# A change to a kernel

A Trainium2 kernel in Tile for eight cores. Each change is traced through the code before it is run; then its result is given, and at the end why.

## The inputs

From the reference program:

~~~python
D_MODEL = 1024
BATCH = 1
SEQ = 512
DEPTH = 1
D_MIX = D_MODEL
D_ATTN = D_MIX // 2
N_ATTN_HEADS = 8
HEAD_DIM = D_ATTN // N_ATTN_HEADS
D_CONV = D_MIX - D_ATTN
CONV_WIDTH = 31
Q_BLOCK = 128
D_IN_PROJ = 3 * D_ATTN + N_ATTN_HEADS + 2 * D_CONV
N_KEYS = 128
N_EXPERTS = N_KEYS * N_KEYS
PEER_HEADS = 8
PEER_QUERY_DIM = 256
PEER_HALF = PEER_QUERY_DIM // 2
PEER_TOPK = 16
PEER_CHUNK = 128
D_PLE = 256
EPS = 1e-6
LN_EPS = 1e-5
kernel_name = "hymba_fox_conformer_peer_layer"
_drawn_inputs = setup_float32
def setup_float32(seed: int = 0) -> dict:
    key = jax.random.key(0)
    ks = jax.random.split(key, 24)
    f32 = jnp.float32
    nrm = lambda k, shape, sc: jax.random.normal(k, shape, f32) * sc
    gain = lambda k, shape: 1.0 + 0.05 * jax.random.normal(k, shape, f32)
    L = DEPTH
    return {
        "x": nrm(ks[0], (BATCH, SEQ, D_MODEL), 1.0),
        "p": nrm(ks[1], (DEPTH, BATCH, SEQ, D_PLE), 1.0),
        "ln_mix": gain(ks[2], (L, D_MODEL)),
        "w_in": nrm(ks[3], (L, D_MODEL, D_IN_PROJ), D_MODEL ** -0.5),
        "b_fgate": 2.0 + 0.5 * jax.random.normal(ks[4], (L, N_ATTN_HEADS), f32),
        "q_norm": gain(ks[5], (L, HEAD_DIM)),
        "k_norm": gain(ks[6], (L, HEAD_DIM)),
        "conv_w": nrm(ks[7], (L, CONV_WIDTH, 1, D_CONV), CONV_WIDTH ** -0.5),
        "conv_b": nrm(ks[8], (L, D_CONV), 0.02),
        "conv_ln_g": gain(ks[9], (L, D_CONV)),
        "conv_ln_b": nrm(ks[10], (L, D_CONV), 0.02),
        "attn_out_norm": gain(ks[11], (L, D_ATTN)),
        "conv_out_norm": gain(ks[12], (L, D_CONV)),
        "w_out": nrm(ks[13], (L, D_MIX, D_MODEL), D_MIX ** -0.5),
        "ln_ffn": gain(ks[14], (L, D_MODEL)),
        "w_peer_q": nrm(ks[15], (L, D_MODEL, PEER_HEADS * PEER_QUERY_DIM), D_MODEL ** -0.5),
        "sub_keys1": nrm(ks[16], (L, N_KEYS, PEER_HALF), PEER_HALF ** -0.5),
        "sub_keys2": nrm(ks[17], (L, N_KEYS, PEER_HALF), PEER_HALF ** -0.5),
        "expert_u": nrm(ks[18], (L, N_EXPERTS, D_MODEL), D_MODEL ** -0.5),
        "expert_v": nrm(ks[19], (L, N_EXPERTS, D_MODEL), PEER_HEADS ** -0.5),
        "ln_pl": gain(ks[20], (L, D_MODEL)),
        "w_pl_gate": nrm(ks[21], (L, D_MODEL, D_MODEL), D_MODEL ** -0.5),
        "w_pl_proj": nrm(ks[22], (L, D_PLE, D_MODEL), D_PLE ** -0.5),
    }
def setup_float32(seed=0):
    import zlib
    import numpy as np
    out = dict(_drawn_inputs(seed))
    spreads = {}
    factors = {'conv_ln_b': 3.472, 'ln_pl': 8.0}
    for name, (base, spread) in spreads.items():
        noise = np.random.default_rng([zlib.crc32(name.encode()), seed]).standard_normal(out[name].shape)
        drawn = base * np.exp(spread * noise) if base else spread * noise
        out[name] = __import__('jax').numpy.asarray(drawn.astype(out[name].dtype))
    for name, factor in factors.items():
        out[name] = (out[name] * factor).astype(out[name].dtype)
    return out
def setup_inputs():
    return {k: jnp.asarray(v).astype(jnp.bfloat16) for k, v in setup_float32(0).items()}
~~~

## The kernel

This version passes the check below. Parts that the changes do not touch are left out, as marked.

~~~python
import numpy as np
import ml_dtypes
import concourse.bass as bass
import concourse.tile as tile
from concourse import mybir
F32 = mybir.dt.float32
BF = mybir.dt.bfloat16
I32 = mybir.dt.int32
AF = mybir.ActivationFunctionType
OP = mybir.AluOpType
AX = mybir.AxisListType
PSUM = bass.MemoryType.PSUM
GROUPS = [list(range(8))]
ALL = ("core_a", "core_b", "hbm")
def input_shard_spec():
    return {
        "b_fgate": (None, ALL),
        "conv_w": (None, None, None, ALL),
        "conv_b": (None, ALL),
        "expert_u": (None, ALL, None),
        "expert_v": (None, ALL, None),
    }
def bc(ap, axis, n):
    u = ap.unsqueeze(axis)
    shape = list(u.shape)
    shape[axis] = n
# ... lines 27 to 33 stand in the diff
    out = outs[0]
    ET = mybir.EngineType
    order = tc.manual_schedule(engines={ET.PE, ET.DVE, ET.Activation, ET.SP})
    order.__enter__()
    pid = G.partition_id()
    def after(inst, dep):
        tc.add_manual_dep(inst.ins, dep.ins.name,
                          mybir.DependencyInfo(mybir.DependencyClass.Sync, mybir.DependencyReason.DATA), reason="order")
        return inst
    def behind(inst, dep):
        tc.add_manual_dep(inst.ins, dep.ins.name,
                          mybir.DependencyInfo(mybir.DependencyClass.NoSync, mybir.DependencyReason.DATA), reason="order")
        return inst
    sb = tc.alloc_tile_pool(name="sb", bufs=1)
    wk = tc.alloc_tile_pool(name="wk", bufs=2)
    wk1 = tc.alloc_tile_pool(name="wk1", bufs=1)
    pa = tc.alloc_tile_pool(name="pa", bufs=4, space=PSUM)
    pb = tc.alloc_tile_pool(name="pb", bufs=4, space=PSUM)
    placed = []
    def t_(shape, dt, name, a=None, b=None):
        a, b = LIFE.get(name, (0, 5)) if a is None else (a, b)
        size = int(np.prod(shape[1:])) * (4 if dt in (F32, I32) else 2)
        size = -(-size // 64) * 64
        off = 0
        for lo, hi in sorted((lo, hi) for lo, hi, pa_, pb_ in placed if pa_ <= b and a <= pb_):
            if off + size <= lo:
                break
            off = max(off, hi)
        placed.append((off, off + size, a, b))
        return sb.tile(list(shape), dt, name=name, offset=off)
    def PA(shape=(128, 512), dt=F32):
        return pa.tile(list(shape), dt, name="pa_t", tag="pa")
    def PB(shape=(128, 512), dt=F32):
        return pb.tile(list(shape), dt, name="pb_t", tag="pb")
# ... lines 68 to 98 left out
    xTs = [t_((128, 8, 256), BF, "xT%d" % h) for h in range(2)]
    D.dma_start_transpose(xTs[0][:], x[0:256, :])
    cst = t_((128, 192), BF, "cst")
    g24 = t_((24, 128), BF, "g24")
    cwr = t_((16, 128), BF, "cwr")
    V.memset(cwr[:], 0.0)
    S.dma_start(g24[0:8, :], ins["ln_mix"][0].rearrange("(c p) -> c p", p=128))
    S.dma_start(cst[:], ca_d[:, :])
    S.dma_start(g24[8:16, :], ins["ln_ffn"][0].rearrange("(c p) -> c p", p=128))
    S.dma_start(g24[16:24, :], ins["ln_pl"][0].rearrange("(c p) -> c p", p=128))
    cw_d = ins["conv_w"][0, :, 0, :]
    S.dma_start(cwr[0:15, :], cw_d[0:30, :].rearrange("(m a) c -> m (a c)", a=2))
    S.dma_start(cwr[15:16, 0:64], cw_d[30:31, :])
    S.preload_act_table_set("natural_log_exp_and_others")
    ident = cst[:, 0:128]
    i2s = cst[:, 128:192]
    win = t_((128, 8, 321), BF, "win")
    w_in = ins["w_in"][0].rearrange("(c p) n -> p c n", p=128)
    wl = []
    with nc.allow_non_contiguous_dma(reason="one gate column"):
        wl.append(G.dma_start(win[:, :, 320:321], w_in[:, :, bass.ds(pid + 1536, 1)]))
    for n, base in enumerate([0, 512, 1024, 1544, 2056]):
        wl.append(G.dma_start(win[:, :, n * 64:(n + 1) * 64], w_in[:, :, bass.ds(pid * 64 + base, 64)]))
    xt1 = after(D.dma_start_transpose(xTs[1][:], x[256:512, :]), wl[2])
# ... lines 123 to 127 left out
    bfg = t_((128, 1), BF, "bfg")
    G.dma_start(bfg[:], ins["b_fgate"][0].partition_broadcast(128))
    qkg = t_((128, 2, 64), BF, "qkg")
    G.dma_start(qkg[:, 0, :], ins["q_norm"][0].partition_broadcast(128))
    G.dma_start(qkg[:, 1, :], ins["k_norm"][0].partition_broadcast(128))
    cft = t_(cf.shape, F32, "cft")
    G.dma_start(cft[:], cf_d[:, :])
    tri, ones_f, selm = cft[:, 0:128], cft[:, 128:256], cft[:, 256:384]
    with nc.allow_non_contiguous_dma(reason="conv bias"):
        cbias_b = t_((64, 1), BF, "cbias_b")
        G.dma_start(cbias_b[:], ins["conv_b"].rearrange("a c -> c a"))
    xo = t_((64, 1024), BF, "xo")
    po = t_((64, 256), BF, "po")
    pin = ins["p"][0, 0]
    G.dma_start(xo[:], x.rearrange("(l s) n -> l s n", s=8)[:, bass.ds(pid, 1), :])
    G.dma_start(po[:], pin.rearrange("(l s) n -> l s n", s=8)[:, bass.ds(pid, 1), :])
    UT = t_((128, 8, 2048), BF, "UT")
    eu = ins["expert_u"][0]
    k12T = t_((128, 2, 128), BF, "k12T")
    iota_i = t_((128, 4, 128), I32, "iota_i")
    G.iota(iota_i[:], [[0, 4], [1, 128]], base=0, channel_multiplier=0)
    iotam = t_((128, 128, 16), BF, "iotam")
    G.iota(iotam[:], [[1, 128], [0, 16]], base=0, channel_multiplier=0, allow_small_or_imprecise_dtypes=True)
    wq = t_((128, 8, 2048), BF, "wq")
    wq_d = ins["w_peer_q"][0].rearrange("(c p) n -> p c n", p=128)
    def warm(n):
        wps = PB((128, 512))
        for _ in range(n):
            T.matmul(wps[:], wsc[:, 0:128], wsc[:], start=True, stop=True)
# ... lines 157 to 160 left out
    warm(5)
    eps6 = t_((128, 1), F32, "eps6")
    V.memset(eps6[:], 1e-6)
    eps6x4 = t_((128, 1), F32, "eps6x4")
    V.memset(eps6x4[:], 4e-6)
    mhalf = t_((128, 1), F32, "mhalf")
    V.memset(mhalf[:], -0.5)
    one = t_((128, 1), F32, "one")
    V.memset(one[:], 1.0)
    uT = t_((128, 544), BF, "uT")
    V.memset(uT[:], 0.0)
    qkn = t_((128, 4, 2, 72), BF, "qkn")
    V.memset(qkn[:, :, 0, 64:67], 1.0)
    lf = t_((128, 2, 4), F32, "lf")
    V.memset(lf[:, 1, :], 0.0)
    gps0 = PB((128, 24), BF)
    T.transpose(gps0[:], g24[:], ident[0:24, 0:24])
    gcol = t_((128, 24), F32, "gcol")
    V.tensor_copy(gcol[:], gps0[:])
    gmix, gffn, gpl = gcol[:, 0:8], gcol[:, 8:16], gcol[:, 16:24]
    warm(3)
    cwp = PB((128, 16), BF)
    T.transpose(cwp[:], cwr[:], ident[0:16, 0:16])
    warm(5)
    xg = t_((128, 8, 512), BF, "xg")
    xsq = t_((128, 8, 512), BF, "xsq")
    ssk = t_((128, 4, 2), F32, "ssk")
    sq64 = t_((128, 64), F32, "sq64")
    rs_ps = PB((128, 4))
    def x_half(hf):
        hs = slice(hf * 256, hf * 256 + 256)
        for c in range(8):
            V.tensor_scalar(xg[:, c, hs], xTs[hf][:, c, :], gmix[:, c:c + 1], None, OP.mult)
        k = 5 + hf
        S.activation(xsq[:, 0:k, hs], xTs[hf][:, 0:k, :], AF.Square)
        V.tensor_tensor(xsq[:, k:8, hs], xTs[hf][:, k:8, :], xTs[hf][:, k:8, :], OP.mult)
    def sums(i):
        for c in range(8):
            T.matmul(rs_ps[:, i:i + 1], xsq[:, c, i * 128:(i + 1) * 128], ones_b[:, 0:1], start=(c == 0), stop=(c == 7))
    def z_mm(i):
        zp = PA((128, 321))
        for c in range(8):
            T.matmul(zp[:], xg[:, c, i * 128:(i + 1) * 128], win[:, c, :], start=(c == 0), stop=(c == 7))
        return zp
    ms = t_((128, 4), F32, "ms")
    r = t_((128, 4), F32, "r")
    nr = t_((128, 4), F32, "nr")
    epq = t_((128, 4), F32, "epq")
    fl = t_((128, 4), F32, "fl")
    fa = t_((128, 4), F32, "fa")
    eg = t_((128, 4, 64), F32, "eg")
    ud = t_((128, 4, 64), BF, "ud")
    vn = t_((128, 4, 64), BF, "vn")
    Fn = t_((128, 4), F32, "Fn")
    zps = {}
    def p_rms(h):
        hc = slice(2 * h, 2 * h + 2)
        V.tensor_scalar(ms[:, hc], rs_ps[:, hc], 1.0 / 1024, 1e-6, OP.mult, OP.add)
        V.tensor_scalar(epq[:, hc], ms[:, hc], 64e-6, None, OP.mult)
        S.activation(r[:, hc], ms[:, hc], AF.Ln)
        S.activation(r[:, hc], r[:, hc], AF.Exp, scale=-0.5)
        V.tensor_scalar(nr[:, hc], r[:, hc], -1.0, None, OP.mult)
    def p_sq(i):
        S.activation(sq64[:], zps[i][:, 0:64], AF.Square, accum_out=ssk[:, i, 0:1])
        S.activation(sq64[:], zps[i][:, 64:128], AF.Square, accum_out=ssk[:, i, 1:2])
    def p_eg(i):
        V.tensor_scalar(eg[:, i, :], zps[i][:, 256:320], nr[:, i:i + 1], 40.0, OP.mult, OP.min)
    def p_f(i):
        V.tensor_scalar(fl[:, i:i + 1], zps[i][:, 320:321], r[:, i:i + 1], bff[:, 0:1], OP.mult, OP.add)
    def p_sig(h):
        e = eg[:, 2 * h:2 * h + 2, :]
        S.activation(e, e, AF.Exp)
        S.activation(e, e, AF.Ln, bias=one[:])
        S.activation(e, e, AF.Exp, scale=-1.0)
    def p_fa():
        V.scalar_tensor_tensor(fa[:], fl[:], -1.0, fl[:], OP.mult, OP.min)
        S.activation(fa[:], fa[:], AF.Exp)
        S.activation(fa[:], fa[:], AF.Ln, bias=one[:])
        V.tensor_scalar(fl[:], fl[:], 0.0, None, OP.min)
    def p_ssk():
        V.tensor_tensor(ssk[:], ssk[:], bc(epq[:], 2, 2), OP.add)
        S.activation(ssk[:], ssk[:], AF.Ln, scale=1.0 / 64)
        S.activation(ssk[:], ssk[:], AF.Exp, scale=-0.5)
    def p_lf():
        V.tensor_tensor(lf[:, 0, :], fl[:], fa[:], OP.subtract)
        for i in range(1, 4):
            V.tensor_tensor(lf[:, 1, i:i + 1], lf[:, 1, i - 1:i], lf[:, 0, i - 1:i], OP.add)
    def p_cum():
        F_ps = PB((128, 4))
        T.matmul(F_ps[:], tri, lf[:, 0, :], start=True, stop=False)
        T.matmul(F_ps[:], ones_f, lf[:, 1, :], start=False, stop=True)
        return F_ps
    def p_u(i):
        V.scalar_tensor_tensor(ud[:, i, :], zps[i][:, 192:256], r[:, i:i + 1], eg[:, i, :], OP.mult, OP.mult)
# ... lines 255 to 271 stand in the diff
    kaT = t_((67, 512), BF, "kaT")
    def tr_qk(which, dst, eng):
        tp = PB((128, 512), BF)
        for i in range(4):
            T.transpose(tp[0:67, i * 128:(i + 1) * 128], qkn[:, i, which, 0:67], ident)
        if eng is S:
            S.activation(dst[:], tp[0:67, :], AF.Copy)
        else:
            V.tensor_copy(dst[:], tp[0:67, :])
    def tr_u(h):
        tp = PB((128, 256))
        for i in range(2):
            for a in range(2):
                T.matmul(tp[64 * a:64 * a + 64, i * 128:(i + 1) * 128], ud[:, 2 * h + i, :], ident,
                         start=(i == 0), stop=(i == 1))
        V.tensor_copy(uT[0:64, 30 + 256 * h:286 + 256 * h], tp[0:64, :])
        S.activation(uT[64:128, 29 + 256 * h:285 + 256 * h], tp[64:128, :], AF.Copy)
    ysa = t_((128, 4, 64), BF, "ysa")
    ysc = t_((128, 4, 64), BF, "ysc")
    pes = [t_((128, 512), BF, "pe%d" % i) for i in range(4)]
    pTs = [t_((128, 512), BF, "pT%d" % i) for i in range(4)]
# ... lines 293 to 312 stand in the diff
        sp = PA((128, 512))
        T.matmul(sp[:, 0:W], qaT[:, i * 128:(i + 1) * 128], kaT[:, 0:W], start=True, stop=False)
        T.matmul(sp[:, W - 128:W], ident, neg, start=False, stop=True)
        V.tensor_reduce(nm[:, i:i + 1], sp[:, 0:W], AX.X, OP.max, negate=True)
        S.activation(pes[i][:, 0:W], sp[:, 0:W], AF.Exp, bias=nm[:, i:i + 1], accum_out=sm[:, i:i + 1])
    def a_t(i):
# ... lines 319 to 328 stand in the diff
            T.matmul(op[:], pTs[i][:, kb * 128:(kb + 1) * 128], vn[:, kb, :], start=(kb == 0), stop=(kb == i))
        sps[i] = op
    def a_o(i):
        S.activation(ysa[:, i, :], sps[i][:], AF.Copy, scale=rc[:, i:i + 1])
# ... lines 333 to 339 stand in the diff
    zps[0] = z_mm(0)
    zps[1] = z_mm(1)
    warm(2)
    D.dma_start(cb[:], cb_d[:, :])
    kn = t_((128, 2, 128), BF, "kn")
    D.dma_start(kn[:, 0, :], ins["sub_keys1"][0])
    D.dma_start(kn[:, 1, :], ins["sub_keys2"][0])
    gains = t_((128, 4, 64), BF, "gains")
    for n, nm_ in enumerate(["attn_out_norm", "conv_out_norm", "conv_ln_g", "conv_ln_b"]):
        D.dma_start(gains[:, n, :], bc(ins[nm_][0].rearrange("(r c) -> r c", r=8), 1, 16))
    cit = t_((128, 2 * NC_), I32, "cit")
    D.dma_start(cit[:], ci_d[:, :])
    after(D.dma_start_transpose(UT[:, :, 0:256], eu[0:256, :]), xt1)
    wo = t_((128, 8, 1024), BF, "wo")
    w_out = ins["w_out"][0].rearrange("(k p) n -> p k n", p=128)
    for k in range(8):
# ... lines 356 to 363 stand in the diff
    S.activation(r[:, 0:2], ms[:, 0:2], AF.Ln)
    S.activation(r[:, 0:2], r[:, 0:2], AF.Exp, scale=-0.5)
    x_half(1)
    p_sq(0)
    p_sq(1)
    V.tensor_scalar(nr[:, 0:2], r[:, 0:2], -1.0, None, OP.mult)
    p_eg(0)
    p_eg(1)
    zps[2] = z_mm(2)
    sums(2)
    sums(3)
# ... lines 375 to 383 stand in the diff
    p_eg(2)
    p_eg(3)
    p_sig(1)
# ... lines 387 to 422 stand in the diff
        with tc.collective(replica_groups=GROUPS, shared_outs=[dst], sems=1, stream=stream) as cc:
            (recv,) = cc.sems
# ... lines 425 to 445 stand in the diff
    mo = t_((128, 2, 4), F32, "mo")
# ... lines 447 to 480 stand in the diff
    wsq = t_((128, 4, 64), F32, "wsq")
    wgc = t_((128, 4, 64), F32, "wgc")
    yac = t_((128, 4, 64), F32, "yac")
    yna = t_((128, 4, 64), BF, "yna")
    ync = t_((128, 4, 64), BF, "ync")
    s1 = t_((128, 4), F32, "s1")
# ... lines 487 to 511 stand in the diff
    V.tensor_tensor(ync[:], wgc[:], bc(rcv[:], 2, 64), OP.mult)
# ... lines 513 to 521 stand in the diff
        for i in range(4):
            for par in range(2):
# ... lines 524 to 531 stand in the diff
    def h_nat(k0, k1):
        for k in range(k0, k1):
            for g in range(2):
                for q in range(4):
                    T.matmul(hn_ps[32 * q:32 * q + 32, g, :], yT2[:, k, 2 * g:2 * g + 2, :].rearrange("p i j -> p (i j)"),
# ... lines 537 to 590 stand in the diff
    wp = t_((128, 2, 1024), BF, "wp")
    D.dma_start(wp[:], ins["w_pl_proj"][0].rearrange("(c p) n -> p c n", p=128))
    wg = t_((128, 8, 1024), BF, "wg")
    D.dma_start(wg[:], ins["w_pl_gate"][0].rearrange("(c p) n -> p c n", p=128))
    ha = t_((128, 16, 4, 8, 16), BF, "ha")
    def u_block(e):
        up = PA((128, 8, 64))
        for c in range(8):
            T.matmul(up[:], UT[:, c, e * 128:(e + 1) * 128], xall[:, :, c, :], start=(c == 0), stop=(c == 7))
        S.activation(ha[:, e, :, :, :], up[:].rearrange("p r (i j) -> p i r j", i=4), AF.Gelu_apprx_tanh)
    s_all = []
    for a in range(2):
        s_ps = PB((128, 2, 2, 128))
        for f in range(2):
            for rr in range(2):
                T.matmul(s_ps[:, f, rr, :], qT[:, f, a, 4 * rr:4 * rr + 4, :].rearrange("p h t -> p (h t)"),
                         k12T[:, f, :], start=True, stop=True)
        s_all.append(s_ps)
    def topk_a(a):
        spk = wk1.tile([128, 4, 128], I32, name="spk")
        V.scalar_tensor_tensor(spk[:].rearrange("p f k -> p (f k)"),
                               s_all[a][:].bitcast(I32).rearrange("p f r k -> p (f r k)"), ~127,
                               iota_i[:].rearrange("p r k -> p (r k)"), OP.bitwise_and, OP.bitwise_or)
# ... lines 614 to 625 left out
        for n, (a0, na, nb, off) in enumerate(SEGS):
            V.tensor_tensor(cand[:, :, off:off + na * nb].rearrange("p r (a b) -> p r a b", a=na),
                            bc(v12[:, 0:2, a0:a0 + na], 3, nb), bc(v12[:, 2:4, 0:nb], 2, na), OP.add)
# ... lines 629 to 632 left out
        V.scalar_tensor_tensor(candp[:].rearrange("p r k -> p (r k)"),
                               cand[:].bitcast(I32).rearrange("p r k -> p (r k)"), ~255,
                               cit[:], OP.bitwise_and, OP.bitwise_or)
# ... lines 636 to 649 left out
        V.tensor_tensor(eg2[:], kk[:], bc(kk[:, :, 0], 2, 16), OP.subtract)
# ... lines 651 to 653 left out
    def topk_b(ib, abb, eg2):
        S.activation(eg2[:], eg2[:], AF.Tanh, scale=0.5)
        val = wk.tile([128, 3, 32], BF, name="val")
        oh = wk1.tile([128, 4, 16, 16], BF, name="oh")
        V.tensor_tensor(oh[:], bc(abb[:], 2, 16), bc(iota16, 1, 4), OP.is_equal)
        den = wk.tile([128, 2, 16], F32, name="den")
        V.tensor_scalar(den[:], eg2[:], -1.0, 1.0, OP.mult, OP.add)
        oh2 = wk1.tile([128, 4, 16, 16], BF, name="oh2")
        V.tensor_tensor(oh2[:], oh[:], bc(ib[:], 3, 16), OP.mult)
        V.reciprocal(den[:], den[:])
        with nc.allow_low_precision("exact small integers"):
            V.tensor_reduce(val[:, 0:2, :].rearrange("p f (r k) -> p (f r) k", r=2), oh2[:].rearrange("p b j k -> p b k j"), AX.X, OP.add)
        V.scalar_tensor_tensor(eg2[:], eg2[:], 1.0, den[:], OP.add, OP.mult)
        zs = wk.tile([128, 2], F32, name="zs")
        V.tensor_reduce(zs[:], eg2[:], AX.X, OP.add)
        V.reciprocal(zs[:], zs[:])
        V.tensor_tensor(val[:, 2, :].rearrange("p (r k) -> p r k", r=2), eg2[:], bc(zs[:], 2, 16), OP.mult)
# ... lines 671 to 674 left out
    def g_hot(vT, ch):
        ts = slice(ch * 16, ch * 16 + 16)
        p1 = wk.tile([128, 128, 16], BF, name="p1")
        p2 = wk.tile([128, 128, 16], BF, name="p2")
        V.tensor_tensor(p2[:], iotam[:], bc(vT[:, 1, ts], 1, 128), OP.is_equal)
        V.tensor_tensor(p1[:], iotam[:], bc(vT[:, 0, ts], 1, 128), OP.is_equal)
        V.tensor_tensor(p1[:], p1[:], bc(vT[:, 2, ts], 1, 128), OP.mult)
        return p1, p2
    def g_chunk(hot, ch, gsend):
        p1, p2 = hot
        for q4 in range(4):
            gp = PB((128, 4, 128))
            for tt in range(4):
                k = q4 * 4 + tt
                T.matmul(gp[:, tt, :], p2[:, :, k], p1[:, :, k], start=True, stop=True)
            t0_ = ch * 16 + q4 * 4
            last = S.activation(gsend[:, :, :, t0_:t0_ + 4].rearrange("p c i t -> p t (c i)"), gp[:], AF.Copy)
        return last
    def g_send(a, gsend):
        gall = t_((128, 8, 16, 32), BF, "gall%d" % a)
        exch(gall[:].rearrange("p r i t -> p r (i t)"), gsend[:].rearrange("p s i t -> p s (i t)"), "e3%d" % a,
             rearrange="R p S f -> S p R f")
# ... lines 697 to 700 left out
    precv = t_((128, 4, 1024), BF, "precv")
    def v_part(j, c0, c1):
# ... lines 703 to 705 left out
        def part(e0, e1):
# ... lines 707 to 739 left out
    after(vv_loads[4], sent)
# ... lines 741 to 759 left out
    ppT = t_((128, 2, 64), BF, "ppT")
    tp = PB((128, 2, 64), BF)
    for c in range(2):
        T.transpose(tp[:, c, :], po[:, c * 128:(c + 1) * 128], ident[0:64, 0:64])
    V.tensor_copy(ppT[:], tp[:])
# ... lines 765 to 768 left out
    pph = t_((128, 2, 256), F32, "pph")
    ppp = PB((128, 2, 256))
    for c in range(2):
        for g in range(2):
            for q in range(4):
                T.matmul(ppp[32 * q:32 * q + 32, g, :], ppT[:, c, 32 * g:32 * g + 32], wp[:, c, q * 256:(q + 1) * 256],
                         start=(c == 0 and g == 0), stop=(c == 1 and g == 1))
    V.tensor_scalar(pph[:], ppp[:], 0.5, None, OP.mult)
    V.tensor_tensor(hnat[:], hnat[:], pph[:], OP.add)
    ov = out[0].rearrange("(g l r) (q n) -> g q l r n", g=2, r=8, q=4)
    tails = {}
    def tail_tiles(g):
        d = {"g": g}
        d["pTp"] = PB((128, 8, 32))
        d["pnat"] = PB((128, 256))
        d["h2T"] = t_((128, 8, 32), F32, "h2T%d" % g, 4.5, 5)
        d["h2g"] = t_((128, 8, 32), BF, "h2g%d" % g, 4.5, 5)
        d["h2s"] = t_((128, 8, 32), BF, "h2s%d" % g, 4.5, 5)
        d["h2p"] = t_((128, 256), F32, "h2p%d" % g, 4.5, 5)
        return d
    def tail_sum(d, n0, n1):
        g, sl = d["g"], slice(32 * d["g"], 32 * d["g"] + 32)
        for n in range(n0, n1):
            for i in range(2):
                j = 2 * g + i
                T.matmul(d["pTp"][:, n, i * 16:(i + 1) * 16], precv[:, j, n * 128:(n + 1) * 128],
                         selj_t[:, j, j * 16:(j + 1) * 16], start=True, stop=True)
        V.tensor_tensor(d["h2T"][:, n0:n1, :], hT[:, n0:n1, sl], d["pTp"][:, n0:n1, :], OP.add)
        S.activation(d["h2s"][:, n0:n1, :], d["h2T"][:, n0:n1, :], AF.Square)
        V.tensor_tensor(d["h2g"][:, n0:n1, :], d["h2T"][:, n0:n1, :], bc(gpl[:, n0:n1], 2, 32), OP.mult)
        for i in range(2):
            j = 2 * g + i
            for q in range(n0 // 2, n1 // 2):
                T.matmul(d["pnat"][32 * q:32 * q + 32, :], selj_t[:, j, sl], precv[:, j, q * 256:(q + 1) * 256],
                         start=(i == 0), stop=(i == 1))
    def tail_nat(d, n0, n1):
        g, pr = d["g"], slice(16 * n0, 16 * n1)
        V.tensor_tensor(d["h2p"][pr, :], hnat[pr, g, :], d["pnat"][pr, :], OP.add)
    def tail_gate(d, n0, n1):
        if n0 == 0:
            d["gps"] = PB((128, 256))
            d["ss2"] = PB((128, 1))
        for n in range(n0, n1):
            for q in range(4):
                T.matmul(d["ss2"][32 * q:32 * q + 32, :], d["h2s"][:, n, :], ones_b[:, 0:1], start=(n == 0), stop=(n == 7))
        for n in range(n0, n1):
            for q in range(4):
                T.matmul(d["gps"][32 * q:32 * q + 32, :], d["h2g"][:, n, :], wg[:, n, q * 256:(q + 1) * 256],
                         start=(n == 0), stop=(n == 7))
    def tail_out(d, engs, nat):
        g = d["g"]
        r2 = wk.tile([128, 1], F32, name="r2")
        V.tensor_scalar(r2[:], d["ss2"][:], 4.0 / 1024, 4e-6, OP.mult, OP.add)
        G.tensor_tensor(r2[:], r2[:], mhalf[:], OP.pow)
        for n0, n1 in nat:
            tail_nat(d, n0, n1)
        th = t_((128, 256), F32, "th%d" % g, 4.5, 5)
        S.activation(th[:], d["gps"][:], AF.Tanh, scale=r2[:])
        V.tensor_tensor(th[:], th[:], pph[:, g, :], OP.mult)
        osend = t_((128, 256), BF, "osend%d" % g, 4.5, 5)
        V.tensor_tensor(osend[:], th[:], d["h2p"][:], OP.add)
        oall = t_((128, 8, 256), BF, "oall%d" % g)
        exch(oall[:], osend[:], "e4%d" % g, repeat="R p f -> S p R f")
        for q in range(4):
            engs[q % len(engs)].dma_start(ov[g, q], oall[q * 32:(q + 1) * 32, :, :])
    v_tile(2)
    d0, d1 = tail_tiles(0), tail_tiles(1)
    p3 = v_part(3, 0, 512)
    p3(0, 16)
    tail_sum(d0, 0, 8)
# ... lines 839 to 846 stand in the diff
    p3(8, 16)
    tail_gate(d1, 0, 4)
    tail_nat(d1, 0, 4)
    tail_sum(d1, 4, 6)
    tail_nat(d1, 4, 6)
    tail_gate(d1, 4, 6)
    tail_sum(d1, 6, 8)
    tail_gate(d1, 6, 8)
    tail_out(d1, (D, S), ((6, 8),))
    order.__exit__(None, None, None)
    for p in (pb, pa, wk1, wk, sb):
        p.release()
~~~

## The check

Each version is built for the chip and then run in the instruction-level simulator with its race detector on. The run must end, and the outputs must be finite and agree with the reference within bounds. A version can fail by a data race, a semaphore race, a deadlock, NaN or inf, wrong values, a read of memory that it has not written, or a refusal by the build. The simulator fills memory that was never written with NaN and refuses most reads of bytes that still belong to an earlier tile. Tile gives a tile its slot at its first write; tiles of one tag take their slots in the order in which the code first writes them, while other ready work may be reordered; a deadlock over slots is found when the kernel is built.

## Change 1, to the kernel above

~~~diff
--- before.py
+++ after.py
@@ -27,7 +27,7 @@
     return u.to_broadcast(shape)
 SEGS = [(0, 1, 16, 0), (1, 1, 8, 16), (2, 2, 5, 24), (4, 4, 3, 34), (8, 8, 1, 46)]
 NC_ = 54
-LIFE = {'xm': (1, 1), 'w': (1, 1), 'wsq': (1, 1), 'wgc': (1, 1), 'yac': (1, 1), 'yna': (1, 1), 'ync': (1, 1), 's2': (1, 1), 'yT2': (1, 1), 'kn': (0, 1), 'xT0': (0, 0), 'xT1': (0, 0), 'cwr': (0, 0), 'cst': (0, 1), 'g24': (0, 0), 'gcol': (0, 5), 'nr': (0, 0), 'sq64': (0, 0), 'gmix_b': (0, 0), 'gmix': (0, 0), 'qkg': (0, 0), 'bfg': (0, 0), 'cwb': (0, 0), 'cbias_b': (0, 0), 'cbias': (0, 0), 'xT': (0, 0), 'win': (0, 0), 'xsq': (0, 0), 'zf': (0, 0), 'ms': (0, 0), 'r': (0, 0), 'sqk': (0, 0), 'ssk': (0, 0), 'epq': (0, 0), 'qkn': (0, 0), 'qt0': (0, 0), 'qkgain': (0, 0), 'vn': (0, 0), 'fl': (0, 0), 'bff': (0, 0), 'fa': (0, 0), 'lf': (0, 0), 'Fn': (0, 0), 'ag': (0, 0), 'eg': (0, 0), 'ud': (0, 0), 'qaT': (0, 0), 'kaT': (0, 0), 'uT': (0, 0), 'cwf': (0, 0), 'dw': (0, 0), 'cvT': (0, 0), 'ysend': (0, 1), 'gains': (0, 1), 'yrecv': (1, 1), 'sq': (1, 1), 'st': (1, 1), 'mo': (1, 1), 'ra': (1, 1), 'mu2': (1, 1), 'yn': (1, 1), 't0': (1, 1), 'e0': (1, 1), 'ta': (1, 1), 's2': (1, 1), 'rcv': (1, 1), 'hsq': (1, 1), 'rb': (1, 1), 'hg': (1, 1), 'wo': (0, 1), 'xo': (0, 1), 'po': (0, 4), 'wp': (2, 4), 'yT': (1, 1), 'pT2': (0, 0), 'xn': (1, 1.5), 'wq': (0, 1.5), 'UT': (0, 3), 'xall': (1, 3), 'k12T': (0, 5), 'qT': (1.5, 5), 'iotam': (0, 5), 'iota_i': (0, 5), 'cit': (0, 5), 'ha': (2, 5), 'vv': (2, 5), 'wg': (2, 5), 'precv': (3.5, 5), 'oall': (5, 5), 'h2p': (3.5, 5), 'h2T': (3.5, 5), 'h2g': (3.5, 5), 'h2s': (3.5, 5), 'r2': (3.5, 5), 'th': (3.5, 5), 'osend': (3.5, 5), 'hT': (1, 5), 'hnat': (1, 5), 'pph': (1, 5), 'xg': (0, 0), 'gsend0': (2, 4), 'gsend1': (2, 4), 'gall0': (2, 4), 'gall1': (2, 5), 'pe0': (0, 0), 'pe1': (0, 0), 'pe2': (0, 0), 'pe3': (0, 0), 'pT0': (0, 0), 'pT1': (0, 0), 'pT2_': (0, 0), 'pT3': (0, 0), 'nm': (0, 0), 'sm': (0, 0), 'rc': (0, 0), 'sqc': (1, 1), 'sqa': (1, 1), 'rv': (1, 1), 's1': (1, 1), 'ysa': (0, 1), 'ysc': (0, 1), 'yrc': (1, 1), 'yra': (1, 1), 'arrived': (1, 5), 'ppT': (4, 4), 'oall0': (4.5, 5), 'oall1': (4.5, 5)}
+LIFE = {'hgb': (1, 1.5), 'xm': (0, 1), 'w': (0, 1), 'wsq': (0, 1), 'wgc': (0, 1), 'yac': (0, 1), 'yna': (0, 1), 'ync': (0, 1), 's2': (0, 1), 'yT2': (1, 1), 'kn': (0, 1), 'xT0': (0, 0), 'xT1': (0, 0), 'cwr': (0, 0), 'cst': (0, 1), 'g24': (0, 0), 'gcol': (0, 5), 'nr': (0, 0), 'sq64': (0, 0), 'gmix_b': (0, 0), 'gmix': (0, 0), 'qkg': (0, 0), 'bfg': (0, 0), 'cwb': (0, 0), 'cbias_b': (0, 0), 'cbias': (0, 0), 'xT': (0, 0), 'win': (0, 0), 'xsq': (0, 0), 'zf': (0, 0), 'ms': (0, 0), 'r': (0, 0), 'sqk': (0, 0), 'ssk': (0, 0), 'epq': (0, 0), 'qkn': (0, 0), 'qt0': (0, 0), 'qkgain': (0, 0), 'vn': (0, 0), 'fl': (0, 0), 'bff': (0, 0), 'fa': (0, 0), 'lf': (0, 0), 'Fn': (0, 0), 'ag': (0, 0), 'eg': (0, 0), 'ud': (0, 0), 'qaT': (0, 0), 'kaT': (0, 0), 'uT': (0, 0), 'cwf': (0, 0), 'dw': (0, 0), 'cvT': (0, 0), 'ysend': (0, 1), 'gains': (0, 1), 'yrecv': (1, 1), 'sq': (1, 1), 'st': (0, 1), 'mo': (0, 1), 'ra': (0, 1), 'mu2': (0, 1), 'yn': (1, 1), 't0': (0, 1), 'e0': (0, 1), 'ta': (1, 1), 'rcv': (0, 1), 'hsq': (1, 1), 'rb': (1, 1.5), 'hg': (1, 1.5), 'wo': (0, 1), 'xo': (0, 1), 'po': (0, 4), 'wp': (2, 4), 'yT': (1, 1), 'pT2': (0, 0), 'xn': (1, 1.5), 'wq': (0, 1.5), 'UT': (0, 3), 'xall': (1, 3), 'k12T': (0, 5), 'qT': (1.5, 5), 'iotam': (0, 5), 'iota_i': (0, 5), 'cit': (0, 5), 'ha': (2, 5), 'vv': (2, 5), 'wg': (2, 5), 'precv': (3.5, 5), 'oall': (5, 5), 'h2p': (3.5, 5), 'h2T': (3.5, 5), 'h2g': (3.5, 5), 'h2s': (3.5, 5), 'r2': (3.5, 5), 'th': (3.5, 5), 'osend': (3.5, 5), 'hT': (1, 5), 'hnat': (1, 5), 'pph': (1, 5), 'xg': (0, 0), 'gsend0': (2, 4), 'gsend1': (2, 4), 'gall0': (2, 4), 'gall1': (2, 5), 'pe0': (0, 0), 'pe1': (0, 0), 'pe2': (0, 0), 'pe3': (0, 0), 'pT0': (0, 0), 'pT1': (0, 0), 'pT2_': (0, 0), 'pT3': (0, 0), 'nm': (0, 0), 'sm': (0, 0), 'rc': (0, 0), 'sqc': (0, 1), 'sqa': (0, 1), 'rv': (0, 1), 's1': (0, 1), 'ysa': (0, 1), 'ysc': (0, 1), 'yrc': (0, 1), 'yra': (0, 1), 'arrived': (1, 5), 'ppT': (4, 4), 'oall0': (4.5, 5), 'oall1': (4.5, 5)}
 def kernel(tc: tile.TileContext, ins: dict, outs: list) -> None:
     nc = tc.nc
     V, S, G, T, D = nc.vector, nc.scalar, nc.gpsimd, nc.tensor, nc.sync
@@ -255,17 +255,18 @@
     def p_q(i):
         V.scalar_tensor_tensor(qkn[:, i, 0, 0:64], zps[i][:, 0:64], ssk[:, i, 0:1], qkgain[:], OP.mult, OP.mult)
     def p_k(i):
-        if i < 2:
-            S.activation(qkn[:, i, 1, 0:64], zps[i][:, 64:128], AF.Copy, scale=ssk[:, i, 1:2])
-        else:
-            V.tensor_scalar(qkn[:, i, 1, 0:64], zps[i][:, 64:128], ssk[:, i, 1:2], None, OP.mult)
+        S.activation(qkn[:, i, 1, 0:64], zps[i][:, 64:128], AF.Copy, scale=ssk[:, i, 1:2])
     def p_v(i):
         S.activation(vn[:, i, :], zps[i][:, 128:192], AF.Copy, scale=r[:, i:i + 1])
     def p_F(F_ps):
         V.tensor_scalar(Fn[:], F_ps[:], -1.0, None, OP.mult)
+        p_q(0)
         V.tensor_copy(qkn[:, :, 1, 64], Fn[:])
+        p_q(1)
         V.tensor_tensor(Fn[:], Fn[:], qkn[:, :, 1, 64], OP.subtract)
+        p_q(2)
         V.tensor_copy(qkn[:, :, 1, 65], Fn[:])
+        p_q(3)
         V.tensor_tensor(Fn[:], Fn[:], qkn[:, :, 1, 65], OP.subtract)
         V.tensor_copy(qkn[:, :, 1, 66], Fn[:])
     qaT = t_((67, 512), BF, "qaT")
@@ -293,20 +294,21 @@
     nm = t_((128, 4), F32, "nm")
     sm = t_((128, 4), F32, "sm")
     rc = t_((128, 4), F32, "rc")
-    cvT = t_((64, 512), BF, "cvT")
+    cvT = t_((128, 512), BF, "cvT")
     dw = t_((128, 16, 64), BF, "dw")
     sps = {}
-    def conv(h, m0, m1):
-        if m0 == 0:
-            sps["c", h] = PB((64, 256))
-        for m in range(m0, m1):
-            T.matmul(sps["c", h][:], dw[:, m, :], uT[:, 2 * m + 256 * h:2 * m + 256 * h + 256], start=(m == 0), stop=(m == 15))
+    def conv(h):
+        sps["c", h] = PB((128, 256))
+        for m in range(0, 16, 2):
+            for a in range(2):
+                T.matmul(sps["c", h][64 * a:64 * a + 64, :], dw[:, m + a, :],
+                         uT[:, 2 * (m + a) + 256 * h:2 * (m + a) + 256 * h + 256], start=(m == 0), stop=(m == 14))
     def conv_out(h):
         S.activation(cvT[:, 256 * h:256 * h + 256], sps["c", h][:], AF.Identity, bias=cbias[:])
     def conv_tr():
-        tc_ = PB((128, 4, 64), BF)
+        tc_ = PB((128, 4, 64))
         for i in range(4):
-            T.transpose(tc_[:, i, :], cvT[:, i * 128:(i + 1) * 128], ident[0:64, 0:64])
+            T.matmul(tc_[:, i, :], cvT[:, i * 128:(i + 1) * 128], i2s, start=True, stop=True)
         V.tensor_copy(ysc[:], tc_[:])
     def a_s(i):
         W = (i + 1) * 128
@@ -319,10 +321,7 @@
         tp = PB((128, 512), BF)
         for kb in range(i + 1):
             T.transpose(tp[:, kb * 128:(kb + 1) * 128], pes[i][:, kb * 128:(kb + 1) * 128], ident)
-        if i == 3:
-            S.activation(pTs[i][:], tp[:], AF.Copy)
-        else:
-            V.tensor_copy(pTs[i][:, 0:(i + 1) * 128], tp[:, 0:(i + 1) * 128])
+        V.tensor_copy(pTs[i][:, 0:(i + 1) * 128], tp[:, 0:(i + 1) * 128])
     def a_v(i):
         op = PB((128, 64))
         for kb in range(i + 1):
@@ -333,7 +332,8 @@
     x_half(0)
     bff = t_((128, 1), F32, "bff")
     qkgain = t_((128, 64), F32, "qkgain")
-    cbias = t_((64, 1), F32, "cbias")
+    cbias = t_((128, 1), F32, "cbias")
+    V.memset(cbias[:], 0.0)
     V.tensor_tensor(dw[:], bc(i2s, 1, 16), bc(cwp[:], 2, 64), OP.mult)
     sums(0)
     sums(1)
@@ -356,8 +356,8 @@
         for b in range(2):
             D.dma_start(wo[:, k, b * 512:(b + 1) * 512], w_out[:, k, b * 512:(b + 1) * 512])
     wq_loads = []
-    for i in range(8):
-        for b in range(4):
+    for b in range(4):
+        for i in range(8):
             wq_loads.append(D.dma_start(wq[:, i, b * 512:(b + 1) * 512], wq_d[:, i, b * 512:(b + 1) * 512]))
     V.tensor_scalar(ms[:, 0:2], rs_ps[:, 0:2], 1.0 / 1024, 1e-6, OP.mult, OP.add)
     V.tensor_scalar(epq[:, 0:2], ms[:, 0:2], 64e-6, None, OP.mult)
@@ -375,9 +375,9 @@
     zps[3] = z_mm(3)
     warm(3)
     V.tensor_scalar(ms[:, 2:4], rs_ps[:, 2:4], 1.0 / 1024, 1e-6, OP.mult, OP.add)
+    p_sig(0)
     S.activation(r[:, 2:4], ms[:, 2:4], AF.Ln)
     S.activation(r[:, 2:4], r[:, 2:4], AF.Exp, scale=-0.5)
-    p_sig(0)
     V.tensor_copy(bff[:], bfg[:])
     V.tensor_scalar(epq[:, 2:4], ms[:, 2:4], 64e-6, None, OP.mult)
     V.tensor_scalar(nr[:, 2:4], r[:, 2:4], -1.0, None, OP.mult)
@@ -387,36 +387,30 @@
     p_u(0)
     p_u(1)
     tr_u(0)
-    warm(2)
+    warm(1)
+    for i in range(4):
+        p_f(i)
     p_u(2)
     p_u(3)
-    for i in range(4):
-        p_f(i)
     p_fa()
-    conv(0, 0, 4)
+    conv(0)
     tr_u(1)
-    conv(0, 4, 16)
+    p_lf()
+    V.tensor_copy(cbias[0:64, :], cbias_b[:])
+    conv_out(0)
+    conv(1)
     p_sq(2)
     p_sq(3)
-    p_lf()
     V.tensor_tensor(qkgain[:], qkg[:, 0, :], qkg[:, 1, :], OP.mult)
     F_ps = p_cum()
-    conv(1, 0, 16)
+    conv_out(1)
+    V.tensor_scalar(qkgain[:], qkgain[:], 0.125, None, OP.mult)
     p_ssk()
-    V.tensor_scalar(qkgain[:], qkgain[:], 0.125, None, OP.mult)
-    V.tensor_copy(cbias[:], cbias_b[:])
-    p_k(0)
-    p_k(1)
-    conv_out(0)
+    conv_tr()
+    warm(2)
+    for i in range(4):
+        p_k(i)
     p_F(F_ps)
-    p_k(2)
-    p_k(3)
-    for i in range(4):
-        p_q(i)
-    conv_out(1)
-    tr_qk(1, kaT, S)
-    conv_tr()
-    tr_qk(0, qaT, V)
     for i in range(4):
         p_v(i)
     def exch(dst, src, stream, **kw):
@@ -425,21 +419,11 @@
             inc = cc.remote_dma_broadcast_einops(dst, src, remote_sem=recv, **kw)
             cc.wait_inc(recv, inc, acquire=[dst])
     yrc = t_((128, 4, 64), BF, "yrc")
+    yra = t_((128, 4, 64), BF, "yra")
     exch(yrc[:].rearrange("p i c -> p (i c)"), ysc[:].rearrange("p i c -> p (i c)"), "e1c", rearrange="R (j S) c -> S (R j) c")
-    yra = t_((128, 4, 64), BF, "yra")
-    a_s(0)
-    a_s(1)
-    a_s(2)
-    a_t(0)
-    a_t(1)
-    hp = PA((128, 8, 64))
-    for n in range(8):
-        T.matmul(hp[:, n, :], xo[:, n * 128:(n + 1) * 128], ident[0:64, 0:64], start=(n == 0), stop=False)
-    hn_ps = PA((128, 2, 256))
-    for g in range(2):
-        for q in range(4):
-            T.matmul(hn_ps[32 * q:32 * q + 32, g, :], ident[0:64, 32 * g:32 * g + 32], xo[:, q * 256:(q + 1) * 256],
-                     start=(g == 0), stop=False)
+    tr_qk(0, qaT, S)
+    tr_qk(1, kaT, V)
+    warm(2)
     sqc = t_((128, 4, 64), F32, "sqc")
     sqa = t_((128, 4, 64), F32, "sqa")
     st = t_((128, 2, 4), F32, "st")
@@ -447,34 +431,6 @@
     rv = t_((128, 4), F32, "rv")
     mu2 = t_((128, 4), F32, "mu2")
     xm = t_((128, 4, 64), F32, "xm")
-    first = S.activation(sqc[:], yrc[:], AF.Square)
-    a_s(3)
-    V.tensor_reduce(st[:, 1, :], yrc[:], AX.X, OP.add)
-    V.tensor_reduce(st[:, 0, :], sqc[:], AX.X, OP.add)
-    V.reciprocal(rc[:], sm[:])
-    a_v(0)
-    a_t(2)
-    stp = PB((128, 2, 4))
-    T.matmul(stp[:].rearrange("p a i -> p (a i)"), selm, st[:].rearrange("p a i -> p (a i)"), start=True, stop=True)
-    a_o(0)
-    a_v(1)
-    a_t(3)
-    a_o(1)
-    V.tensor_scalar(mo[:], stp[:], 1.0 / 512, None, OP.mult)
-    a_v(2)
-    V.tensor_tensor(mu2[:], mo[:, 1, :], mo[:, 1, :], OP.mult)
-    a_v(3)
-    V.tensor_tensor(mu2[:], mo[:, 0, :], mu2[:], OP.subtract)
-    V.tensor_scalar(rv[:], mu2[:], 0.0, 1e-5, OP.max, OP.add)
-    S.activation(rv[:], rv[:], AF.Ln)
-    S.activation(rv[:], rv[:], AF.Exp, scale=-0.5)
-    a_o(2)
-    S.preload_act_table_set("gelu_apprx_tanh_and_others")
-    for i in range(4):
-        V.scalar_tensor_tensor(xm[:, i, :], yrc[:, i, :], mo[:, 1, i:i + 1], gains[:, 2, :], OP.subtract, OP.mult)
-    V.tensor_scalar(ysa[:, 3, :], sps[3][:], rc[:, 3:4], None, OP.mult)
-    exch(yra[:].rearrange("p i c -> p (i c)"), ysa[:].rearrange("p i c -> p (i c)"), "e1a", rearrange="R (j S) c -> S (R j) c")
-    warm(4)
     t0 = t_((128, 4, 64), F32, "t0")
     e0 = t_((128, 4, 64), F32, "e0")
     w = t_((128, 4, 64), F32, "w")
@@ -487,25 +443,69 @@
     s2 = t_((128, 4), F32, "s2")
     ra = t_((128, 4), F32, "ra")
     rcv = t_((128, 4), F32, "rcv")
+    a_s(3)
+    a_s(2)
+    V.tensor_reduce(st[:, 1, :], yrc[:], AX.X, OP.add)
+    S.activation(sqc[:], yrc[:], AF.Square)
+    a_s(1)
+    a_s(0)
+    V.tensor_reduce(st[:, 0, :], sqc[:], AX.X, OP.add)
+    stp = PB((128, 2, 4))
+    a_t(3)
+    T.matmul(stp[:].rearrange("p a i -> p (a i)"), selm, st[:].rearrange("p a i -> p (a i)"), start=True, stop=True)
+    V.tensor_scalar(mo[:], stp[:], 1.0 / 512, None, OP.mult)
+    V.reciprocal(rc[:], sm[:])
+    V.tensor_tensor(mu2[:], mo[:, 1, :], mo[:, 1, :], OP.mult)
+    a_v(3)
+    a_t(2)
+    V.tensor_tensor(mu2[:], mo[:, 0, :], mu2[:], OP.subtract)
+    a_v(2)
+    a_t(1)
+    V.tensor_scalar(rv[:], mu2[:], 0.0, 1e-5, OP.max, OP.add)
+    a_o(3)
+    a_v(1)
+    a_t(0)
+    a_o(2)
+    S.activation(rv[:], rv[:], AF.Ln)
+    S.activation(rv[:], rv[:], AF.Exp, scale=-0.5)
+    a_v(0)
+    a_o(1)
+    for i in range(4):
+        V.scalar_tensor_tensor(xm[:, i, :], yrc[:, i, :], mo[:, 1, i:i + 1], gains[:, 2, :], OP.subtract, OP.mult)
+    a_o(0)
+    exch(yra[:].rearrange("p i c -> p (i c)"), ysa[:].rearrange("p i c -> p (i c)"), "e1a", rearrange="R (j S) c -> S (R j) c")
+    for i in range(4):
+        V.scalar_tensor_tensor(t0[:, i, :], xm[:, i, :], rv[:, i:i + 1], gains[:, 3, :], OP.mult, OP.add)
+    hp = PA((128, 8, 64))
+    for n in range(8):
+        T.matmul(hp[:, n, :], xo[:, n * 128:(n + 1) * 128], ident[0:64, 0:64], start=(n == 0), stop=False)
+    hn_ps = PA((128, 2, 256))
+    for g in range(2):
+        for q in range(4):
+            T.matmul(hn_ps[32 * q:32 * q + 32, g, :], ident[0:64, 32 * g:32 * g + 32], xo[:, q * 256:(q + 1) * 256],
+                     start=(g == 0), stop=False)
+    tkk = PB((128, 2, 128), BF)
+    for f in range(2):
+        T.transpose(tkk[:, f, :], kn[:, f, :], ident)
+    warm(4)
+    V.tensor_scalar(e0[:], t0[:], -1.0, 40.0, OP.mult, OP.min)
+    S.activation(e0[:], e0[:], AF.Exp)
+    S.activation(e0[:], e0[:], AF.Ln, bias=one[:])
+    S.activation(e0[:], e0[:], AF.Exp, scale=-1.0)
+    V.tensor_copy(k12T[:], tkk[:])
     for h in range(2):
         hh = slice(2 * h, 2 * h + 2)
-        for i in range(2 * h, 2 * h + 2):
-            V.scalar_tensor_tensor(t0[:, i, :], xm[:, i, :], rv[:, i:i + 1], gains[:, 3, :], OP.mult, OP.add)
-        S.activation(e0[:, hh, :], t0[:, hh, :], AF.Tanh, scale=0.5)
-    for h in range(2):
-        hh = slice(2 * h, 2 * h + 2)
-        V.scalar_tensor_tensor(w[:, hh, :], e0[:, hh, :], 1.0, t0[:, hh, :], OP.add, OP.mult)
-        for i in range(2 * h, 2 * h + 2):
-            V.scalar_tensor_tensor(wsq[:, i, :], w[:, i, :], 1.0, w[:, i, :], OP.mult, OP.mult, accum_out=s2[:, i:i + 1])
-    S.preload_act_table_set("natural_log_exp_and_others")
+        V.tensor_tensor(w[:, hh, :], t0[:, hh, :], e0[:, hh, :], OP.mult)
+    for i in range(4):
+        V.scalar_tensor_tensor(wsq[:, i, :], w[:, i, :], 1.0, w[:, i, :], OP.mult, OP.mult, accum_out=s2[:, i:i + 1])
     sp2 = PB((128, 4))
     T.matmul(sp2[:], selm, s2[:], start=True, stop=True)
     V.tensor_tensor(wgc[:], w[:], bc(gains[:, 1, :], 1, 4), OP.mult)
     for i in range(4):
-        second = V.scalar_tensor_tensor(sqa[:, i, :], yra[:, i, :], 1.0, yra[:, i, :], OP.mult, OP.mult, accum_out=s1[:, i:i + 1])
-    S.activation(rcv[:], sp2[:], AF.Ln, bias=eps6x4[:], scale=1.0 / 512)
+        V.scalar_tensor_tensor(sqa[:, i, :], yra[:, i, :], 1.0, yra[:, i, :], OP.mult, OP.mult, accum_out=s1[:, i:i + 1])
+    S.activation(rcv[:], sp2[:], AF.Ln, bias=eps6[:], scale=1.0 / 512)
     S.activation(rcv[:], rcv[:], AF.Exp, scale=-0.5)
-    warm(1)
+    warm(2)
     sp1 = PB((128, 4))
     T.matmul(sp1[:], selm, s1[:], start=True, stop=True)
     warm(1)
@@ -513,9 +513,6 @@
     V.tensor_tensor(yac[:], yra[:], bc(gains[:, 0, :], 1, 4), OP.mult)
     S.activation(ra[:], sp1[:], AF.Ln, bias=eps6[:], scale=1.0 / 512)
     S.activation(ra[:], ra[:], AF.Exp, scale=-0.5)
-    for i, d in enumerate(wq_loads):
-        if 2 <= i:
-            after(d, first if i < 18 else second)
     yT2 = t_((128, 8, 4, 16), BF, "yT2")
     def folded(part, src):
         fp = PB((128, 4, 64))
@@ -524,8 +521,8 @@
                 T.matmul(fp[64 * par:64 * par + 64, i, :], src[:, i, :], foldm[:, par, :], start=(i == 0), stop=(i == 3))
         V.tensor_copy(yT2[:, 4 * part:4 * part + 4, :, :].rearrange("p r i j -> p i r j"),
                       fp[:].rearrange("p i (r j) -> p i r j", r=4))
-    def h_t(part):
-        for n in range(8):
+    def h_t(part, n0, n1):
+        for n in range(n0, n1):
             for k in range(4 * part, 4 * part + 4):
                 T.matmul(hp[:, n, :], wo[:, k, n * 128:(n + 1) * 128], yT2[:, k, :, :].rearrange("p i j -> p (i j)"),
                          start=False, stop=(part == 0 and k == 3 and n == 7))
@@ -537,54 +534,51 @@
                              wo[:, k, q * 256:(q + 1) * 256], start=False, stop=(k == 3 and g == 1))
     folded(1, ync)
     V.tensor_tensor(yna[:], yac[:], bc(ra[:], 2, 64), OP.mult)
-    h_t(1)
+    h_t(1, 0, 4)
     folded(0, yna)
-    h_t(0)
+    h_t(1, 4, 8)
+    h_t(0, 0, 8)
     hT = t_((128, 8, 64), F32, "hT")
     hsq = t_((128, 8, 64), BF, "hsq")
     hg = t_((128, 8, 64), F32, "hg")
+    hgb = t_((128, 8, 64), BF, "hgb")
     S.activation(hsq[:], hp[:], AF.Square)
+    V.tensor_tensor(hgb[:], hp[:], bc(gffn[:], 2, 64), OP.mult)
     V.tensor_tensor(hg[:], hp[:], bc(gffn[:], 2, 64), OP.mult)
-    h_nat(4, 7)
+    h_nat(4, 6)
     ssp = PB((128, 64))
     for n in range(8):
         T.matmul(ssp[:], ones_b[:], hsq[:, n, :], start=(n == 0), stop=(n == 7))
-    h_nat(7, 8)
-    h_nat(0, 4)
     rb = t_((128, 64), F32, "rb")
     S.activation(rb[:], ssp[:], AF.Ln, bias=eps6[:], scale=1.0 / 1024)
     S.activation(rb[:], rb[:], AF.Exp, scale=-0.5)
     S.preload_act_table_set("gelu_apprx_tanh_and_others")
     xn = t_((128, 8, 64), BF, "xn")
     V.tensor_tensor(xn[:], hg[:], bc(rb[:], 1, 8), OP.mult)
-    V.tensor_copy(hT[:], hp[:])
     xall = t_((128, 8, 8, 64), BF, "xall")
     exch(xall[:].rearrange("p r c t -> p r (c t)"), xn[:].rearrange("p c t -> p (c t)"), "e2",
          repeat="R p f -> S p R f")
     hnat = t_((128, 2, 256), F32, "hnat")
-    V.tensor_copy(hnat[:], hn_ps[:])
     arrived = t_((1, 256), BF, "arrived")
     D.dma_start(arrived[:], xall[0:1, 0, 0:4, :])
     for e0_, e1_ in ((256, 512), (512, 1024), (1024, 1536), (1536, 2048)):
         D.dma_start_transpose(UT[:, :, e0_:e1_], eu[e0_:e1_, :])
-    tkk = PB((128, 2, 128), BF)
-    for f in range(2):
-        T.transpose(tkk[:, f, :], kn[:, f, :], ident)
-    V.tensor_copy(k12T[:], tkk[:])
     qT = t_((128, 2, 2, 8, 32), BF, "qT")
     for hh in range(2):
         qp = PB((128, 8, 64))
         for m in range(8):
             col = (hh * 8 + m) * 128
             for c in range(8):
-                T.matmul(qp[:, m, :], wq[:, c, col:col + 128], xn[:, c, :], start=(c == 0), stop=(c == 7))
+                T.matmul(qp[:, m, :], wq[:, c, col:col + 128], hgb[:, c, :], start=(c == 0), stop=(c == 7))
         for f in range(2):
-            dstv = qT[:, f, :, hh * 4:(hh + 1) * 4, :].rearrange("p a h t -> p h a t")
-            srcv = qp[:].rearrange("p (h f) (a t) -> p f h a t", f=2, a=2)[:, f]
-            if f == 0:
-                S.activation(dstv, srcv, AF.Copy)
-            else:
-                V.tensor_copy(dstv, srcv)
+            V.tensor_tensor(qT[:, f, :, hh * 4:(hh + 1) * 4, :].rearrange("p a h t -> p h a t"),
+                            qp[:].rearrange("p (h f) (a t) -> p f h a t", f=2, a=2)[:, f],
+                            bc(rb[:].rearrange("p (a t) -> p a t", a=2), 1, 4), OP.mult)
+        if hh == 0:
+            V.tensor_copy(hT[:], hp[:])
+            h_nat(6, 8)
+    h_nat(0, 4)
+    V.tensor_copy(hnat[:], hn_ps[:])
     vv = t_((128, 16, 1024), BF, "vv")
     ev = ins["expert_v"][0].rearrange("(e p) n -> p e n", p=128)
     vv_loads = [D.dma_start(vv[:, i * 2:(i + 1) * 2, :], ev[:, i * 2:(i + 1) * 2, :]) for i in range(8)]
@@ -839,8 +833,8 @@
     p3 = v_part(3, 512, 768)
     p3(0, 8)
     tail_gate(d0, 0, 8)
+    tail_out(d0, (D,), ((0, 8),))
     p3(8, 16)
-    tail_out(d0, (D,), ((0, 8),))
     p3 = v_part(3, 768, 1024)
     p3(0, 8)
     tail_sum(d1, 0, 4)
~~~

### Trace

1. The hunks in order.
- LIFE: `hgb` added as (1,1.5). `xm`, `w`, `wsq`, `t0`, `e0`, `sqc`, `yrc`, `yra` and others go from (1,1) to (0,1). `rb` and `hg` go to (1,1.5). `yT2` stays (1,1) and `wo` (0,1).
- `p_k` all on ScalarE; `p_F` interleaves `p_q`.
- `cvT` 128 rows; `conv` split into two partition halves; `conv_tr` becomes fp32 matmuls with `i2s`.
- `a_t` copies all on VectorE. `cbias` 128 rows with a memset.
- `wq` load order; `p_sig(0)` earlier; conv/gate block reordered.
- Attention order 3..0; `hp`, `hn_ps`, `tkk` moved; tanh sigmoid becomes Exp/Ln/Exp; `eps6x4` becomes `eps6`; pacing of `wq_loads` removed.
- `h_t` ranges; `hgb`; qT scaled by `rb`; `hT`, `hnat` and part of `h_nat` moved later.
- `tail_out(d0)` before `p3(8, 16)`.

2. conv. For m=0, a=0 writes rows 0:64 from `dw[:, 0, :]` with start, and a=1 writes rows 64:128 from `dw[:, 1, :]` with start. At m=6 they add slices 6 and 7 of `dw`; at m=14, slices 14 and 15 stop. Does one start clear the other's bits? The Trainium skill's PSUM page says a first matmul clears bank × written quadrants; 0-63 and 64-127 are different quadrants. The contraction is all 128 rows, so there is only one row tile. That closes it.

3. `conv(0)` now runs before `tr_u(1)`. It reads columns up to 2*15+255=285. `tr_u(0)` writes `uT[0:64, 30:286]` and `uT[64:128, 29:285]`, so column 285 of the lower half is not yet written by data. `V.memset(uT[:], 0.0)` filled it, and its tap is `cwr[15, 64:128]`, left at zero by `V.memset(cwr[:], 0.0)`. The product is 0 either way.

4. Sum of halves. `dw` is `i2s` times `cwp` with p=(a c), so `i2s` is two stacked 64-identities. `T.matmul(tc_[:, i, :], cvT[...], i2s)` gives [128,64] with both halves added: 128 rows of contraction, 1 KiB of output, each i complete in one matmul. `cbias` is zero in 64:128 by its memset, and `V.tensor_copy(cbias[0:64, :], cbias_b[:])` precedes `conv_out(0)`, so bias enters once. Rounding each half to bf16 adds a small error only.

5. Gate values before use: `bff` copied before the `p_f` calls; `p_fa` before `p_lf`; `p_lf` before `p_cum`. `p_sig(0)` needs `eg` 0:2, written by `p_eg(0)` and `p_eg(1)`. `p_ssk` follows all four `p_sq`; `epq` is written in both halves; `qkgain` is scaled before `p_q` inside `p_F`. The `Fn` residual chain keeps its order, and `p_q` touches only index 0 of qkn's third axis.

6. PB slots (4). In order: tr_u(0), wps, c0, tr_u(1), c1, F_ps, tc_, wps, two tr_qk. At `tc_`, c0 is freed by `conv_out(0)`, and the tr_u(1) copies are earlier on both engines. F_ps waits for `p_F`, which follows the `ysc` copy on VectorE and does not hold up `tc_`. Then tp3, stp, op3, tp2 fill four slots; op2 uses tp3's, tp1 uses stp's after `mo`, op1 uses tp2's. For tp0 the holders are op3, op2, tp1, op1; `a_o(3)` stands earlier on ScalarE and the tp1 copy earlier on VectorE. No cycle.

7. PA slots (4). `a_s(3)` needs a `zps` slot, and the last reads are `p_v`, ahead of it. `hp` and `hn_ps` follow the four sp tiles, each freed by its Exp. `hp` is kept until `V.tensor_copy(hT[:], hp[:])`, and `hn_ps` until the hnat copy; both precede the u_block tiles printed later.

8. Attention: `rc` is the reciprocal of whole `sm` after all `a_s`; every `a_t(i)` copies `0:(i+1)*128`, exactly what `a_v(i)` reads. All four ysa blocks are written by `a_o` before the e1a exchange.

9. Receivers. Peers write `yrc` and `yra`; both lives are now (0,1), so no phase-0 bytes lie under them. The `acquire=[dst]` waits still precede the reads. `xm`, `st`, `sqc`, `t0`, `e0` and `w` are likewise lifted off phase-0 tiles. The growth of roughly 11 KiB in phase 0 sits on about 145 KiB of printed tiles; the wq, UT and wo sizes are unchanged.

10. Sigmoid. Inputs are min(-t0,40), so Exp stays near 2.4e17 and Ln is finite; Exp(-Ln(1+e^-t)) is the sigmoid. Previously w was t0(1+tanh)=2·silu with eps 4e-6; now w is silu with `eps6`. Scales agree. All three functions are in the natural-log/exp set, already loaded, and the Gelu set is preloaded before Gelu. The scaled `conv_ln_b` is covered by the min.

11. hp group. One start at n=0 for the bank, columns disjoint; h_t covers (1,0..4), (1,4..8), (0,0..8): every k and n once. h_nat covers 4..6, 6..8, 0..4: every k once, before the hnat copy.

12. qT. `hgb` is hp·gffn in bf16, and the product is scaled by `rb`, per token, afterwards: the norm commutes with contraction over channels. Shapes: source [128,4,2,32], `rb` view [128,2,32] broadcast to [128,4,2,32], destination [128,4,2,32]. One input in PSUM, one in SBUF: legal.

13. Do the late `h_nat(6, 8)` and `h_nat(0, 4)` read dead bytes? They read `yT2` (1,1) and `wo` (0,1), while qT (1.5,5), 2048 bytes, is already being written and may by LIFE be placed over them. Unprinted placements prevent an exact offset. `yT2` is 1024 bytes, followed by `hT` (1,5), 2048, then `hsq`, so qT hardly fits in yT2's own hole. If it does lie over either, Tile's release for the older tile depends on all its accessors, so qT's VectorE write would wait for PE's `h_nat(0, 4)`. On PE only qp for hh=0, h_nat and qp for hh=1 stand before that; they need `hgb`, `wq` and two PB slots, none waiting on qT. That costs delay but forms no cycle. `rb`, `hgb` and `hg` are (1,1.5), sharing no bytes with qT.

14. Removed waits: `first` and `second` only paced the wq loads; the matmuls still wait for their data by Tile. The wq bytes are (0,1.5), unshared in phase 0. The remaining transposes stay behind `arrived`. Lines that might use those names are left out, so nothing rests on them.

15. `tail_out(d0)` moves after `tail_gate(d0, 0, 8)`, its last producer, and frees gps earlier. Every core takes the same order, so its exchange does not wait on the later part.

16. Weighing: no fault is met. The riskiest access is the late `h_nat` reading `yT2` and `wo` beside qT. It closes because no PE instruction up to `h_nat(0, 4)` waits on qT. The forecast is a pass, with the unprinted placement as the residual doubt.

Verdict before the run: it passes the check (chance of passing: 77 in 100).

### Result

The version passed the check.

## Why change 1 passed

A near version deadlocked:

~~~text
concourse.bass_interp.DeadlockException: Deadlock detected!
Tile pa_t_558 (needed by I-559, InstMatmult from kernel.py::316) is waiting for a slot of tag 'pa' of pool 'pa' (bufs=4); all of that tag's slots are held by pa_t_259, pa_t_268, pa_t_362, pa_t_387.
If the tiles on a line above must be live at the same time, raise bufs= for their tag or give some of them another tag.
Core 0, ins I-560, InstMatmult from kernel.py::317 deadlocked waiting for instruction I-559, InstMatmult from kernel.py::316 to start in instruction I-560
Core 0, ins I-561, InstTensorReduce from kernel.py::318 deadlocked waiting for instruction I-560, InstMatmult from kernel.py::317 to complete in instruction I-561
[cut]
~~~

From that version to this one (the hunks that bear on the fault; 2 others are left out):

~~~diff
--- before.py
+++ after.py
@@ -411,4 +412,6 @@
         p_k(i)
     p_F(F_ps)
+    for i in range(4):
+        p_v(i)
     def exch(dst, src, stream, **kw):
         with tc.collective(replica_groups=GROUPS, shared_outs=[dst], sems=1, stream=stream) as cc:
@@ -443,6 +446,4 @@
     a_s(3)
     a_s(2)
-    for i in range(4):
-        p_v(i)
     V.tensor_reduce(st[:, 1, :], yrc[:], AX.X, OP.add)
     S.activation(sqc[:], yrc[:], AF.Square)
~~~

The tightest place is tag `pa` at the first score tile. Its four slots are all taken by `zps[0]` to `zps[3]` from `z_mm`, and `a_s(3)` opens with `sp = PA((128, 512))`. A tile gives its slot back only after all its accessors, and the last reader of each `zps[i]` is `p_v(i)` on ScalarE. This version issues `for i in range(4): p_v(i)` right after `p_F(F_ps)`, ahead of `a_s(3)`, so the slots come free.

The near version put that loop after `a_s(3)` and `a_s(2)`. ScalarE keeps its written order under `manual_schedule`, so `p_v(0)` stood behind the `Exp` of `a_s(3)`. That `Exp` needs the score matmul, and the matmul needs a slot that only `p_v` can free. The message shows this: I-559 waits for tag `pa`, whose four holders are pa_t_259, pa_t_268, pa_t_362 and pa_t_387: the four `zps`, the only tiles of that tag that the printed code writes before `a_s(3)`. I-560 and the TensorReduce I-561 wait behind it, matching the first lines of `a_s`. The rule comes from the code's order together with the message.

On a chip. No chip run of this version is shown, and a pass in the simulator leaves that open.

The trace in hindsight. The forecast was right. Step 7 decided it: it named the `zps` slots and placed `p_v` ahead of `a_s(3)`, although step 16 ranked the late `h_nat` as the riskier access.

Step 6 is false in one place: "tc_, wps, two tr_qk", then "tp3". The code has another `warm(2)` after `tr_qk(1, kaT, V)`, so one more PB tile stands between. No instruction reads it, and the no-cycle finding stands.

Two descriptions are also off, and nothing turns on them. Step 1 calls the `conv_tr` matmuls fp32, but `cvT` and `i2s` are bf16 and only the PSUM tile is fp32. Step 10 speaks of three functions where the code calls two, Exp and Ln, in three steps.

Step 9 (unprinted tiles) and step 13 (placement of `qT`) rested on unseen lines. The pass settles both doubts for the simulator only.

To carry over. When attention steps or evacuations are reordered around a PSUM tag whose slots are all held, check that the last reader of at least one held tile precedes, on its own engine, any instruction that depends on the next tile of that tag.
